# A change to a kernel

A Trainium2 kernel in raw Bass. Each change is traced through the code before it is run; then its result is given, and at the end why.

## The inputs

From the reference program:

~~~python
D_MODEL = 1024
BATCH = 1
SEQ = 256
DEPTH = 1
FOX_HEADS = 8
FOX_HEAD_DIM = 64
FOX_WIDTH = FOX_HEADS * FOX_HEAD_DIM
RET_HEADS = 4
RET_HEAD_DIM = 128
RET_WIDTH = RET_HEADS * RET_HEAD_DIM
MIX_WIDTH = FOX_WIDTH + RET_WIDTH
D_FF = 4 * D_MODEL
Q_BLOCK = 128
RET_CHUNK = 128
ROPE_BASE = 10000.0
EPS = 1e-6
N_MOD = 6
IN_COLS = 4 * FOX_WIDTH + FOX_HEADS + 4 * RET_WIDTH
DEPTH_2 = 2
NSA_HEADS = 8
NSA_KV_GROUPS = 2
NSA_HPG = NSA_HEADS // NSA_KV_GROUPS
NSA_HEAD_DIM = 64
NSA_WIDTH = NSA_HEADS * NSA_HEAD_DIM
NSA_KV_WIDTH = NSA_KV_GROUPS * NSA_HEAD_DIM
NSA_N_KV = 6
CMP_BLOCK = 32
CMP_STRIDE = 16
SEL_BLOCK = 64
SEL_TOP_N = 16
WINDOW = 512
NSA_QBLOCK = 64
POOL_WINDOWS = (2, 4, 8, 16)
POOL_GROUPS = len(POOL_WINDOWS)
POOL_WIDTH = D_MODEL - NSA_WIDTH
POOL_GROUP_DIM = POOL_WIDTH // POOL_GROUPS
A_IN = NSA_WIDTH + NSA_N_KV * NSA_KV_WIDTH + 3 * NSA_HEADS + POOL_WIDTH
GLA_HEADS = 4
GLA_KEY_WIDTH = D_MODEL // 2
GLA_VAL_WIDTH = D_MODEL
GLA_GATE_RANK = 16
def setup_inputs(seed=0):
    out = dict(first_inputs(seed))
    for name, value in second_inputs(seed + 1).items():
        if name != "x":
            out[name + "_2"] = value
    return out
def setup_inputs(seed=0):
    import zlib
    import numpy as np
    out = dict(_drawn_inputs(seed))
    spreads = {}
    factors = {'q_norm_gain': 8.0,
     'k_norm_gain': 8.0,
     'fox_out_gain': 8.0,
     'ret_out_gain': 7.239,
     'a_cmp_pos_2': 7.672,
     'a_cmp_b1_2': 54.69,
     'c_gate_b_2': 5.543}
    for name, (base, spread) in spreads.items():
        noise = np.random.default_rng([zlib.crc32(name.encode()), seed]).standard_normal(out[name].shape)
        drawn = base * np.exp(spread * noise) if base else spread * noise
        out[name] = __import__('jax').numpy.asarray(drawn.astype(out[name].dtype))
    for name, factor in factors.items():
        out[name] = (out[name] * factor).astype(out[name].dtype)
    return out
~~~

## The kernel

This version passes the check below. Parts that the changes do not touch are left out, as marked.

~~~python
from contextlib import ExitStack
import concourse.bass as bass
from concourse import mybir
F32 = mybir.dt.float32
F32R = mybir.dt.float32r
BF16 = mybir.dt.bfloat16
ACT = mybir.ActivationFunctionType
ALU = mybir.AluOpType
AX = mybir.AxisListType.X
P = 128
D = 1024
S = 256
# ... lines 13 to 22 left out
LEAD = 3
# ... lines 24 to 27 left out
MLP_TILES = 4 * MLP_STEPS
# ... lines 29 to 38 left out
T_AIN = T_MLP0 + MLP_TILES
T_AOUT = T_AIN + BLK * len(A_IN)
# ... lines 41 to 85 left out
NCMP = 15
HC = 8 * NCMP
# ... lines 88 to 130 left out
def block_program(nc, dram, out):
    with ExitStack() as ctx:
# ... lines 133 to 144 left out
        proj = sb("proj", [P, NT, 3072])
# ... lines 146 to 179 left out
        nsm = sb("nsm", [64, 258])
# ... lines 181 to 186 left out
        AT = ctx.enter_context(nc.psum_tensor("AT", [P, 4, 512], F32))
# ... lines 188 to 226 left out
        nt_lo, kc_hi = sem("nt_lo"), sem("kc_hi")
        nt_tr, nt_done, kb_done, c_mm, c_z, c_e, c_gel, c2_mm, c2_done, cs_mm, cs_sub, cs_exp, cs_p = [sem(n) for n in (
            "nt_tr", "nt_done", "kb_done", "c_mm", "c_z", "c_e", "c_gel", "c2_mm", "c2_done", "cs_mm", "cs_sub",
# ... lines 230 to 251 left out
        RT_, GVR = 1816, 2840
# ... lines 253 to 261 left out
        GRP = [(0, [0, 1, 2, 3]), (0, [4, 5, 6, 7]), (1, [0, 1]), (1, [2, 3]), (1, [4, 5]), (1, [6, 7])]
        HEAD_ORDER = [0, 1, 4, 5, 2, 3, 6, 7]
        GROUPS = [(br, t, heads) for br in (0, 0, 1) for t, heads in GRP]
        NF = len(GRP)
# ... lines 266 to 287 left out
        def _(sp):
# ... lines 289 to 360 left out
            for b, (col, n) in enumerate(A_IN):
                fetch_block(dram["a_w_in_2"][0], T_AIN + BLK * b, col, n)
# ... lines 363 to 375 left out
        def _(pool):
# ... lines 377 to 382 left out
            def bcast(dst, src):
                return pool.dma_start(dst, src.unsqueeze(0).broadcast_to([P, src.shape[0]]))
# ... lines 385 to 407 left out
            pool.wait_ge(at_mm, NF)
# ... lines 409 to 420 left out
            pool.dma_start(nsm[:, 64:66], dram["a_cmp_b1_2"][0].rearrange("i e -> e i"),
                           allow_slow_non_contiguous=True).then_inc(ld_nsm, 16)
            for c in range(2):
                pool.dma_start(nsm[:, 66 + 64 * c:130 + 64 * c], dram["a_cmp_w2_2"][0][0]).then_inc(ld_nsm, 16)
            pool.dma_start(nsm[:, 194:258], dram["a_cmp_w2_2"][0][1]).then_inc(ld_nsm, 16)
# ... lines 426 to 465 left out
        def _(act):
# ... lines 467 to 472 left out
            def hi_to(s1):
                while nxt[0] <= s1:
                    s = nxt[0]
                    r = raw_of(s)
                    act.wait_ge(raw_full[r % RAW], raw_full_at(r))
                    if s >= SPL:
                        act.wait_ge(w_used, s - SPL + 1)
                    nc.scalar.activation(whi[:, s % SPL, :], raw_slot(r), ACT.Copy).then_inc(hi_done, 1)
                    nxt[0] += 1
            def tiles(s0, s1, after, first=()):
                for s in range(s0, s1):
                    if s - s0 not in first:
                        hi_to(s + LEAD)
                    for step in after.get(s - s0, ()):
                        step()
                    hi_to(s + LEAD)
# ... lines 489 to 506 left out
            def mlp(m, s0):
# ... lines 508 to 523 left out
                hi_to(s0 + 3)
# ... lines 525 to 534 left out
                hi_to(s0 + 7)
# ... lines 536 to 542 left out
                hi_to(s0 + MLP_TILES - (4 if long_tail else 7))
                square_hi(MLP_STEPS - 2)
                hi_to(s0 + MLP_TILES - (2 if long_tail else 3))
                square_hi(MLP_STEPS - 1)
                hi_to(s0 + MLP_TILES - 1)
# ... lines 548 to 584 left out
            hi_to(0)
            h_quarter(0)
            hi_to(2)
# ... lines 588 to 591 left out
            act.dma_start(bfor[:, :], dram["b_forget"].broadcast_to([P, 8])).then_inc(ld_sm, 16)
# ... lines 593 to 596 left out
            for g in range(1, BLK):
                hi_to(FIRST_BLOCKS * g + 1)
                h_quarter(g)
                hi_to(FIRST_BLOCKS * g + 2)
# ... lines 601 to 616 left out
            def minus_cum():
                act.wait_ge(cum_mm, 1)
                act.wait_ge(acc_zero, 4)
                nc.scalar.activation(kT[64:72, :].rearrange("r (h s) -> r h s", h=8),
                                     AT[64:72, 1, 0:S].unsqueeze(1).broadcast_to([8, 8, S]), ACT.Copy,
# ... lines 622 to 643 left out
            def exps(n):
                br, t, heads = GROUPS[n]
                act.wait_ge(at_max, n + 1)
                if n >= 2:
                    act.wait_ge(at_tr, n - 1)
                w = 512 // len(heads)
                for u, h in enumerate(heads):
                    ins = nc.scalar.activation(pr[:, n % 2, u * w:(u + 1) * w], AT[:, S_BANK[n], u * w:(u + 1) * w],
                                               ACT.Exp, bias=nmax[:, n % 2, u:u + 1],
                                               accum_out=rsum[:, t, 8 * br + h:8 * br + h + 1])
                ins.then_inc(at_exp, 1)
# ... lines 655 to 680 left out
            tiles(T_IN, T_OUT, {
# ... lines 682 to 685 left out
                14: [lambda: heads_out(4), lambda: heads_out(5), lambda: exps(0)],
                15: [lambda: heads_out(6), lambda: heads_out(7), lambda: exps(1)],
                16: [lambda: block_out(3, T_IN + 16, FV), lambda: probs_out(0), lambda: exps(2)],
                17: [lambda: probs_out(1), lambda: exps(3)], 18: [lambda: probs_out(2), lambda: exps(4)],
                19: [lambda: probs_out(3), lambda: exps(5), lambda: fox_squares(0)], 20: [lambda: probs_out(4)],
# ... lines 691 to 707 left out
            hi_to(T_MLP0 - 1)
            mod_row_out(4)
            hi_to(T_MLP0)
            sq_half(0, 0)
            hi_to(T_MLP0 + 1)
# ... lines 713 to 717 left out
            hi_to(T_MLP0 + 3)
# ... lines 719 to 722 left out
            hi_to(T_AIN + 1)
            for q in range(4):
                quarter_hi(3, q)
                hi_to(T_AIN + 3) if q == 1 else None
            def keys_twice(src, t):
                nc.scalar.activation(acc[:, KD + 256 * t:KD + 256 * (t + 1)].rearrange("p (g a d) -> p g a d", g=2, a=2),
                                     src.rearrange("p (g d) -> p g d", g=2).unsqueeze(2).broadcast_to([P, 2, 2, 64]), ACT.Copy)
            def queries_out():
                act.wait_ge(w_used, T_AIN + 8)
                for t in range(NT):
                    nc.scalar.activation(
                        acc[:, QD + D * t:QD + D * (t + 1)].rearrange("p (h a d) -> p h a d", h=8, a=2),
                        bank(B_AIN + 1, t).rearrange("p (h d) -> p h d", h=8).unsqueeze(2).broadcast_to([P, 8, 2, 64]),
                        ACT.Copy, scale=0.125).then_inc(bank_free[(B_AIN + 1) % 2], 1)
            def window_out():
                act.wait_ge(w_used, T_AIN + 12)
                for t in range(NT):
                    keys_twice(bank(B_AIN + 2, t)[:, 0:128], t)
                    nc.scalar.activation(proj[:, t, 1152:1304], bank(B_AIN + 2, t)[:, 128:280], ACT.Copy)\
                        .then_inc(bank_free[B_AIN % 2], 1)
            def keys_out():
                act.wait_ge(w_used, T_AIN + 4)
                for t in range(NT):
                    nc.scalar.activation(
                        proj[:, t, KDUP:KDUP + 512].rearrange("p (c a d) -> p c a d", c=4, a=2),
                        bank(B_AIN, t)[:, 0:256].rearrange("p (c d) -> p c d", c=4).unsqueeze(2).broadcast_to([P, 4, 2, 64]),
                        ACT.Copy)
                    keys_twice(bank(B_AIN, t)[:, 256:384], t)
                    nc.scalar.activation(proj[:, t, 896:1024], bank(B_AIN, t)[:, 384:512], ACT.Copy)\
                        .then_inc(bank_free[B_AIN % 2], 1)
            def nt_out(f, dst, n=64):
                act.wait_ge(nt_tr, f + 1)
                b = AT[0:n, 2 if f == 7 else 2 + f % 2, :]
                nc.scalar.activation(dst, b if len(dst.shape) == 2 else b.rearrange("d (h s) -> d h s", h=4),
                                     ACT.Copy).then_inc(nt_done, 1)
            def q_out(f):
                t, j = (f - 3) // 2, (f - 3) % 2
                nt_out(f, q_tile(j, t), P)
            def hidden_bias():
                act.wait_ge(c_mm, 1)
                act.wait_ge(ld_nsm, 80)
                for i in range(2):
                    ins = nc.scalar.activation(gel[:, 0, 30 * i:30 * i + 30], AT[0:64, 0, 32 * i:32 * i + 30], ACT.Identity,
                                               bias=nsm[:, 64 + i:65 + i])
                ins.then_inc(c_z, 1)
            def gelu_exp():
                act.wait_ge(c_e, 1)
                nc.scalar.activation(gel[:, 3, :], gel[:, 2, :], ACT.Exp, scale=-GELU_C).then_inc(c_gel, 1)
            def branch_gates():
                act.wait_ge(bank_free[0], 2 * ((B_AIN + 2) // 2) + 2)
                nc.scalar.activation(proj[:, :, N_GT:N_GT + 24], proj[:, :, N_GT:N_GT + 24], ACT.Exp,
                                     scale=-1.0).then_inc(gate_exp, 1)
            def cmp_exp():
                act.wait_ge(cs_sub, 1)
                nc.scalar.activation(proj[:, 0, CSB:CSB + 240], proj[:, 0, CSB:CSB + 240], ACT.Exp).then_inc(cs_exp, 1)
            def cmp_out():
                act.wait_ge(ct_tr, 1)
                nc.scalar.activation(proj[0:HC, 0, PCT:PCT + S], AT[0:HC, 0, 0:S], ACT.Copy).then_inc(ct_done, 1)
            def u_out():
                act.wait_ge(w_used, T_AIN + 16)
                for t in range(NT):
                    nc.scalar.activation(proj[:, t, N_U:N_U + 512], bank(B_AIN + 3, t), ACT.Copy).then_inc(bank_free[1], 1)
            def means_out():
                for k in range(2):
                    act.wait_ge(pm_mm, k + 1)
                    nc.scalar.activation(proj[:, 1, RT_ + 512 * k:RT_ + 512 * (k + 1)], PJ[:, k, :],
                                         ACT.Copy).then_inc(pm_done, 1)
            def pooled_hi():
                for g in range(4):
                    act.wait_ge(py_mm, g // 2 + 1)
                    nc.scalar.activation(hT_hi[:, 4 + g, :], PJ[:, 2 + g // 2, (g % 2) * S:(g % 2 + 1) * S], ACT.Copy,
                                         scale=pscale[:, g:g + 1]).then_inc(pl_hi, 1)
            def nsa_hi(t):
                act.wait_ge(at_pv, PV_DONE[1][t])
                act.wait_ge(cv_mm, 1)
                act.wait_ge(w_used, T_AOUT)
                nc.scalar.activation(hT_hi[:, 0:4, rows_of(t)], AT[:, NSA_O[t], :].rearrange("p (c s) -> p c s", c=4),
                                     ACT.Copy).then_inc(on_hi, 1)
            tiles(T_AIN, T_AOUT, {
                3: [keys_out],
                4: [lambda f=f: nt_out(f, kT[:, f * 512:(f + 1) * 512], P) for f in range(2)],
# ... lines 804 to 810 stand in the diff
                14: [cmp_out, lambda: exps(10)],
                15: [u_out, lambda: exps(11), means_out, lambda: exps(12), pooled_hi, lambda: exps(13)],
            }, range(12, 15))
            tiles(T_AOUT, T_AOUT + 4, {
                0: [lambda: exps(14)], 1: [lambda: exps(15)], 2: [lambda: exps(16)],
                3: [lambda: nsa_hi(0), lambda: exps(17)],
            }, range(4))
            hi_to(T_MLP1 + 1)
            nsa_hi(1)
            for q in range(4):
                quarter_hi(5, q)
                hi_to(T_MLP1 + 3) if q == 1 else None
            mlp(1, T_MLP1)
            act.wait_ge(ld_gla, 96)
            act.wait_ge(ffT_mm, 1)
            nc.scalar.activation(wsm2[:, :, 0:16], wsm[:, :, :], ACT.Copy).then_inc(wsm_hi_done, 1)
            hi_to(T_CIN + 1)
            for q in range(4):
                hi_to(T_CIN + 1 + q) if q in (1, 2) else None
                quarter_hi(6, q)
            def rank_out():
                act.wait_ge(aT_mm, 1)
                nc.scalar.activation(aT, AT[0:32, 0, 0:S], ACT.Copy).then_inc(aT_done, 1)
            def gla_ln():
                for t in range(NT):
                    act.wait_ge(z_abs, t + 1)
                    ins = nc.scalar.activation(pr[:, t, :], prT[:, t, :], ACT.Exp, scale=-1.0)
                link(ins)
                for t in range(NT):
                    nc.scalar.activation(prT[:, t, :], pr[:, t, :], ACT.Ln, bias=1.0).then_inc(z_ln, 1)
            def gla_exps(t):
                act.wait_ge(b_mm, t + 1)
                a, b, c = GLA_E[t]
                nc.scalar.activation(a, AT[:, 2 * t, :], ACT.Exp).then_inc(eb_done, 1)
                nc.scalar.activation(b, AT[:, 2 * t, :], ACT.Exp, scale=-1.0).then_inc(eb_done, 1)
                nc.scalar.activation(c, AT[:, 2 * t + 1, :], ACT.Exp).then_inc(eb_done, 1)
            def decays():
                act.wait_ge(b_mm, 3)
                nc.scalar.activation(dec[:, :, :].rearrange("p a b -> p (a b)"), AT[:, 0, 0:16], ACT.Exp)\
                    .then_inc(eb_done, 1)
            def g_out(f):
                act.wait_ge(g_tr, f + 1)
                nc.scalar.activation((qT, kT)[f % 2][:, 0:D].rearrange("d (h s) -> d h s", h=4)[:, :, rows_of(f // 2)],
                                     AT[:, (1, 2, 3, 1)[f], :].rearrange("d (h s) -> d h s", h=4),
                                     ACT.Copy).then_inc(g_trd, 1)
            def gla_squares(t):
                act.wait_ge(go_mm, t + 1)
                for h in range(4):
                    c = slice(256 * (h % 2), 256 * (h % 2 + 1))
                    ins = nc.scalar.activation((sc, pr)[t][:, h // 2, c], AT[:, 2 * t + h // 2, c], ACT.Square,
                                               accum_out=stat[:, S_GO + 4 * t + h:S_GO + 4 * t + h + 1])
                ins.then_inc(sq_done, 1)
            r_at = lambda j, t: proj[:, t, 2048 + 512 * j:2048 + 512 * (j + 1)]
            def r_gates(j):
                gate_table() if j == 0 else None
                act.wait_ge(w_used, T_CIN + 20 + 4 * j)
                for t in range(NT):
                    gate(bank(B_CIN + 4 + j, t), r_at(j, t)).then_inc(gt_sig, 1)
            tiles(T_CIN, T_COUT, {
                3: [lambda: block_out(B_CIN, T_CIN + 4, 0, scale=P ** -0.5)], 4: [rank_out],
                5: [gla_ln], 7: [lambda: block_out(B_CIN + 1, T_CIN + 8, 512)],
                8: [lambda: gla_exps(0), lambda: gla_exps(1)], 9: [decays],
                11: [lambda: block_out(B_CIN + 2, T_CIN + 12, 1024)] + [lambda f=f: g_out(f) for f in range(3)],
                12: [lambda: g_out(3)], 15: [lambda: block_out(B_CIN + 3, T_CIN + 16, 1536)],
                19: [lambda: r_gates(0), lambda: gla_squares(0)],
                20: [lambda: gla_squares(1)],
                22: [lambda: quarter_hi(7, 0), lambda: quarter_hi(7, 1)],
                23: [lambda: hi_to(T_CIN + 27), lambda: r_gates(1)],
# ... lines 879 to 882 left out
            hi_to(T_MLP2 + 1)
            for q in range(4):
                quarter_hi(8, q)
                hi_to(T_MLP2 + 3) if q == 1 else None
            mlp(2, T_MLP2)
        @block.vector
        def _(dve):
# ... lines 890 to 896 left out
            wide = lambda a, d: a.unsqueeze(2).broadcast_to([P, a.shape[1], d])
            nxt, last_ada = [0], [-1]
            def lo_to(s1):
                raw_to(W_AT[s1 + 1] if s1 + 1 < T_END else len(RAW_SEQ))
# ... lines 901 to 935 left out
            def tiles(s0, s1, after, first=()):
                for s in range(s0, s1):
                    if s - s0 not in first:
                        raw_to(raw_of(s + LEAD) + 1)
                    for step in after.get(s - s0, ()):
                        step()
                    lo_to(s + LEAD)
# ... lines 943 to 991 left out
            def out_norm(n, pb, s_end, stage):
                lo_to(s_end[1] - 1)
                ln_half(n, pb, 0, 0, s_end)
                lo_to(s_end[1])
                ln_half(n, pb, 0, 1, s_end)
                lo_to(s_end[1] + 1)
# ... lines 998 to 1004 left out
            def mlp(m, s0):
# ... lines 1006 to 1025 left out
                lo_to(s0 + 2)
# ... lines 1027 to 1029 left out
                lo_to(s0 + 3)
                dve.wait_ge(uhi_done, j0 + 1)
                tt(ulo[:, 0, :], AT[:, 3, :], uhi[:, 0, :].bitcast(F32), ALU.subtract).then_inc(ulo_done, 1)
                lo_to(s0 + 6)
                square(1, between=lambda: lo_to(s0 + 7))
# ... lines 1035 to 1040 left out
                if m == 2:
                    lo_to(s0 + MLP_TILES - 4)
                    square(MLP_STEPS - 2)
                    lo_to(s0 + MLP_TILES - 2)
                    square(MLP_STEPS - 1)
                else:
                    lo_to(s0 + MLP_TILES - 7)
                    square(MLP_STEPS - 2, between=lambda: lo_to(s0 + MLP_TILES - 6))
                    lo_to(s0 + MLP_TILES - 4)
                    square(MLP_STEPS - 1, between=lambda: lo_to(s0 + MLP_TILES - 3))
                lo_to(s0 + MLP_TILES - 1)
# ... lines 1052 to 1074 left out
            def ff_start():
                dve.wait_ge(ff_mm, 1)
                lf2 = lambda k: lf[:, k, :].rearrange("p (t h) -> p t h", t=NT)
                link(tt(lf2(0), AT[:, 0, 0:16].rearrange("p (t h) -> p t h", t=NT),
                        bfor[:, :].unsqueeze(1).broadcast_to([P, NT, 8]), ALU.add))
# ... lines 1080 to 1099 left out
            def cum_rows():
                dve.wait_ge(cum_mm, 1)
                dve.wait_ge(ld_sel, 32)
                nc.vector.tensor_copy(qT[96:104, :].rearrange("r (h s) -> r h s", h=8),
                                      AT[96:104, 1, S:2 * S].unsqueeze(1).broadcast_to([8, 8, S])).then_inc(cum_done, 1)
# ... lines 1105 to 1137 left out
            def rotate(b, dst, k):
# ... lines 1139 to 1141 left out
                for t in range(NT):
                    xh = bank(b, t).rearrange("p (h d) -> p h d", h=4)
                    cos = cst[:, C_COS + P * t:C_COS + P * (t + 1)].unsqueeze(1).broadcast_to([P, 4, P])
                    sin = cst[:, C_SIN + P * t:C_SIN + P * (t + 1)].unsqueeze(1).broadcast_to([P, 4, P])
# ... lines 1146 to 1210 left out
                dve.wait_ge(mod_row, 6)
                for j in range(2):
                    h = qT[:, t * D + 512 * j:t * D + 512 * (j + 1)]
                    stt(h, h, rstd[:, c:c + 1], mod(3)[:, half(j)], ALU.mult, ALU.add).then_inc(src_ready, 1)
            dve.wait_ge(mod_row, 4)
            lo_to(T_MLP0 - 1)
            norm2_half(0, 0)
            lo_to(T_MLP0)
            norm2_half(0, 1)
            norm2_end(0, lambda: lo_to(T_MLP0 + 1))
            norm2_half(1, 0, lambda: quarter_lo(2, 0))
            norm2_half(1, 1)
            norm2_end(1, lambda: quarter_lo(2, 1))
            quarter_lo(2, 2)
            quarter_lo(2, 3)
            mlp(0, T_MLP0)
            lo_to(T_AIN + 1)
            dve.wait_ge(mod_row, 8)
            for t in range(NT):
                for h in range(2):
                    add_gated(B_MLP0, t, h, (T_AIN, T_AIN), mod(5)).then_inc(src_ready, 1)
                for j in range(2):
                    quarter_lo(3, 2 * t + j)
                lo_to(T_AIN + 3)
            def block_keys():
                dve.wait_ge(ld_nsa, 48)
                dve.wait_ge(ld_nsm, 80)
                for i in range(2):
                    dve.wait_ge(nt_done, i + 1)
                    for a in range(2):
                        own = slice(64 * a, 64 * a + 64)
                        src = kT[own, i * 512:(i + 1) * 512].rearrange("d (g c j) -> d j g c", g=2, j=16)
                        dst = acc[own, KB + 480 * i:KB + 480 * (i + 1)].rearrange("d (b m g c) -> d b m g c", b=2, m=8, g=2)
                        for b in range(2):
                            pos = acc[own, KPOS + 16 * i + 8 * b:KPOS + 16 * i + 8 * b + 8]
                            ins = tt(dst[:, b], src[:, a::2, :, b:b + NCMP],
                                     pos.unsqueeze(2).unsqueeze(3).broadcast_to([64, 8, 2, NCMP]), ALU.add)
                    ins.then_inc(kb_done, 1)
            def q_low(f):
                t, j = (f - 3) // 2, (f - 3) % 2
                dve.wait_ge(nt_done, f + 1)
                own = q_tile(j, t)[64:P]
                tt(own, AT[64:P, 2 + f % 2, :].rearrange("d (h s) -> d h s", h=4), own.bitcast(F32), ALU.subtract)\
                    .then_inc(nt_lo, 1)
            def k_low(f, br):
                dve.wait_ge(nt_done, f + 1)
                tt(kst[:, K_HI[br] + 1, :], AT[:, 2, :], kst[:, K_HI[br], :].bitcast(F32), ALU.subtract).then_inc(nt_lo, 1)
            def gelu_start():
                dve.wait_ge(c_z, 1)
                link(tt(gel[:, 1, :], gel[:, 0, :], gel[:, 0, :], ALU.mult))
                link(ts(gel[:, 1, :], gel[:, 1, :], 0.044715, 1.0, ALU.mult, ALU.add))
                tt(gel[:, 2, :], gel[:, 1, :], gel[:, 0, :], ALU.mult).then_inc(c_e, 1)
            def gelu_end():
                dve.wait_ge(c_gel, 1)
                link(ts(gel[:, 3, :], gel[:, 3, :], 1.0, None, ALU.add))
                link(nc.vector.reciprocal(gel[:, 4, :], gel[:, 3, :]))
                link(tt(gel[:, 5, :], gel[:, 4, :], gel[:, 0, :], ALU.mult))
                nc.vector.tensor_copy(proj[0:64, 1, GVR:GVR + HC].rearrange("e (g a c) -> e g a c", g=2, a=4),
                                      gel[:, 5, 30:60].rearrange("e (g c) -> e g c", g=2).unsqueeze(2).broadcast_to(
                                          [64, 2, 4, NCMP])).then_inc(c_gel, 1)
            def compressed_out():
                dve.wait_ge(c2_mm, 1)
                kc = AT[:, 0, 64:94].rearrange("p (g c) -> p g c", g=2)
                nc.vector.tensor_copy(kcst[:, :, :, NCMP:16], nhalf[:, 0:4].rearrange("p (a g c) -> p a g c", a=2, g=2))\
                    .then_inc(c2_done, 1)
# ... lines 1276 to 1281 stand in the diff
            gate_of = proj[:, :, N_GT:N_GT + 24].rearrange("p t (h b) -> p t h b", b=3)
            def gates_out():
                dve.wait_ge(gate_exp, 1)
                gt = proj[:, :, N_GT:N_GT + 24]
                link(ts(gt, gt, 1.0, None, ALU.add))
                link(nc.vector.reciprocal(gt, gt))
            csf = proj[:, 0, CSB:CSB + 240]
            cs = csf.rearrange("p (t h c) -> p t h c", t=NT, h=8)
            csr = csf.rearrange("p (r c) -> p r c", c=NCMP)
            m01 = cst[:, C_M01:C_M01 + 30].rearrange("p (t c) -> p t c", t=NT).unsqueeze(2).broadcast_to([P, NT, 8, NCMP])
            mng = cst[:, C_MNG:C_MNG + 30].rearrange("p (t c) -> p t c", t=NT).unsqueeze(2).broadcast_to([P, NT, 8, NCMP])
            def cmp_max():
                dve.wait_ge(cs_mm, 2)
                both = AT[:, 0, :].rearrange("p (t h a c) -> p t h a c", t=NT, h=8, a=2)
                link(nc.vector.tensor_copy(cs, both[:, :, :, 1, 0:NCMP]))
                link(tt(cs, cs, both[:, :, :, 0, 0:NCMP], ALU.add))
                link(tt(cs, cs, m01, ALU.mult))
                link(tt(cs, cs, mng, ALU.add))
                link(nc.vector.tensor_reduce(cred[:, 0, :], csr, AX, ALU.max))
                tt(csr, csr, wide(cred[:, 0, :], NCMP), ALU.subtract).then_inc(cs_sub, 1)
            def cmp_probs():
                dve.wait_ge(cs_exp, 1)
                link(tt(cs, cs, m01, ALU.mult))
                link(nc.vector.tensor_reduce(cred[:, 1, :], csr, AX, ALU.add))
                link(ts(cred[:, 1, :], cred[:, 1, :], 1e-30, None, ALU.max))
                link(nc.vector.reciprocal(cred[:, 2, :], cred[:, 1, :]))
                by_head = cred[:, 2, :].rearrange("p (t h) -> p t h", t=NT)
                link(tt(by_head, by_head, gate_of[:, :, :, 0], ALU.mult))
                tt(csr, csr, wide(cred[:, 2, :], NCMP), ALU.mult).then_inc(cs_p, 1)
            def weigh(n):
                br, t, heads = GROUPS[n]
                dve.wait_ge(at_exp, n + 1)
                h = slice(8 * br + heads[0], 8 * br + heads[-1] + 1)
                v = rinv[:, t, h]
                link(ts(v, rsum[:, t, h], 1e-30, None, ALU.max))
                link(nc.vector.reciprocal(v, v))
                link(tt(v, v, gate_of[:, t, heads[0]:heads[-1] + 1, 1 + br], ALU.mult))
                p_ = pr[:, n % 2, :].rearrange("p (u k) -> p u k", u=len(heads))
                tt(p_, p_, wide(v, 512 // len(heads)), ALU.mult).then_inc(at_w, 1)
            def nsa_lo(t):
                dve.wait_ge(on_hi, t + 1)
                tt(hT_lo[:, 0:4, rows_of(t)], AT[:, NSA_O[t], :].rearrange("p (c s) -> p c s", c=4),
                   hT_hi[:, 0:4, rows_of(t)].bitcast(F32), ALU.subtract).then_inc(on_lo, 1)
            def pooled_lo():
                for g in range(4):
                    dve.wait_ge(pl_hi, 2 * (g // 2) + 2)
                    stt(hT_lo[:, 4 + g, :], PJ[:, 2 + g // 2, (g % 2) * S:(g % 2 + 1) * S], pscale[:, g:g + 1],
                        hT_hi[:, 4 + g, :].bitcast(F32), ALU.mult, ALU.subtract).then_inc(pl_lo, 1)
# ... lines 1330 to 1343 stand in the diff
                2: [lambda: maxima(16), lambda: probs_out(14), lambda: weigh(15)],
                3: [lambda: nsa_lo(0), lambda: maxima(17), lambda: probs_out(15), lambda: weigh(16)],
            }, range(4))
            lo_to(T_AOUT + 7)
            probs_out(16)
            weigh(17)
            lo_to(T_MLP1)
            probs_out(17)
            lo_to(T_MLP1 + 1)
            nsa_lo(1)
            out_norm(0, B_AOUT, (T_AOUT + 6, T_AOUT + 8), 5)
            mlp(1, T_MLP1)
            dve.wait_ge(wsm_hi_done, 2)
            tt(wsm2[:, :, 16:32], wsm[:, :, :], wsm2[:, :, 0:16].bitcast(F32), ALU.subtract).then_inc(wsm_done, 1)
            lo_to(T_CIN + 1)
            for t in range(NT):
                ln_half(1, B_MLP1, t, 0, (T_CIN, T_CIN))
                ln_half(1, B_MLP1, t, 1, (T_CIN, T_CIN))
                lo_to(T_CIN + 3) if t else None
                ln_end(1, t)
                quarter_lo(6, 2 * t)
                quarter_lo(6, 2 * t + 1)
                lo_to(T_CIN + 2)
            la = lambda t: acc[:, LOGA + 512 * t:LOGA + 512 * (t + 1)]
            def gla_abs():
                for t in range(NT):
                    dve.wait_ge(z_mm, t + 1)
                    link(tt(la(t), AT[:, 2 + t, :], acc[:, GB:GB + 512], ALU.add))
                    stt(prT[:, t, :], la(t), -1.0, la(t), ALU.mult, ALU.max).then_inc(z_abs, 1)
            def gla_log():
                for t in range(NT):
                    dve.wait_ge(z_ln, t + 1)
                    stt(la(t), la(t), 0.0, prT[:, t, :], ALU.min, ALU.subtract).then_inc(loga_done, 1)
            def gla_qk():
                for t in range(NT):
                    q, k = proj[:, t, 0:512], proj[:, t, 512:1024]
                    a, b, c = GLA_E[t]
                    dve.wait_ge(eb_done, 3 * t + 3)
                    tt(q, q, a, ALU.mult)
                    link(tt(kT[:, D + 512 * t:D + 512 * (t + 1)], k, c, ALU.mult))
                    tt(k, k, b, ALU.mult).then_inc(kz_done, 1)
            def gla_causal():
                for t in range(NT):
                    dve.wait_ge(ga_mm, t + 1)
                    tt(prT[:, t, :].rearrange("p (h s) -> p h s", h=4),
                       AT[:, 2 + t, :].rearrange("p (h s) -> p h s", h=4),
                       cst[:, C_CAU:C_CAU + P].unsqueeze(1).broadcast_to([P, 4, P]), ALU.mult).then_inc(ga_done, 1)
            st = lambda n, h: acc[:, ST + D * n + 256 * h:ST + D * n + 256 * (h + 1)]
            def state(n):
                dve.wait_ge(eb_done, 7)
                for j in range(2):
                    dve.wait_ge(up_st, 2 * n + j + 1)
                    for h in (2 * j, 2 * j + 1):
                        ups = AT[:, j, 256 * (h % 2):256 * (h % 2 + 1)]
                        if n == 0:
                            ins = nc.vector.tensor_copy(st(0, h), ups)
                        else:
                            ins = stt(st(n, h), st(n - 1, h), dec[:, h, n:n + 1], ups, ALU.mult, ALU.add)
                    ins.then_inc(st_done, 1)
                    dve.wait_ge(st_done, 2 * n + j + 1)
            def gla_var(t):
                dve.wait_ge(sq_done, 14 + t + 1)
                variance(S_GO + 4 * t, 4, 256, LN_EPS)
            r_at = lambda j, t: proj[:, t, 2048 + 512 * j:2048 + 512 * (j + 1)]
            logit = lambda j, t: bank(B_CIN + 4 + j, t)
            out_at = lambda j, t: proj[:, t, half(j)]
            def r_gain(j):
                for t in range(NT):
                    dve.wait_ge(gt_sig, 2 + 2 * j + t + 1)
                    tt(out_at(j, t).rearrange("p (h d) -> p h d", h=2),
                             logit(j, t).rearrange("p (h d) -> p h d", h=2),
                             acc[:, NG:NG + 256].unsqueeze(1).broadcast_to([P, 2, 256]), ALU.mult).then_inc(bank_free[j], 1)
# ... lines 1416 to 1452 left out
        def _(pe):
# ... lines 1454 to 1650 left out
            def softmax_scores(n):
                br, t, heads = GROUPS[n]
                fox = n < NF
                before = [g for g in range(0 if fox else NF, n) if S_BANK[g] == S_BANK[n]]
# ... lines 1655 to 1658 left out
                mm(AT[:, S_BANK[n], :].rearrange("p (u k) -> p u k", u=n_heads)[:, :, kw - P:kw], identb[:, :],
                   negb[:, :].unsqueeze(1).broadcast_to([P, n_heads, P]), start=True, stop=False, skip_group_check=True)
# ... lines 1661 to 1672 left out
            def prob_transposes(n):
# ... lines 1674 to 1676 left out
                if n >= NF:
                    pe.wait_ge(at_w, n - NF + 1)
# ... lines 1679 to 1760 left out
            def turn(f):
                t = f % 2
                pe.wait_ge(at_exp, NF)
# ... lines 1764 to 1772 left out
            def fox_quarters():
                transposes(1, 0, from_proj, [(at_trd, NF)])
# ... lines 1775 to 1832 left out
            mod_sums(0)
            zeros(5)
            for s, (b, i) in enumerate(FIRST):
                if b == FIRST_BLOCKS - 1 and i < BLK - 1:
                    zeros(2, 1)
                    mod_sums(i + 1)
                    zeros(1, 1)
                for t in range(NT):
                    if t == 0:
                        if b == 0:
                            pe.wait_ge(h0_lo, 2 * (i + 1))
                        pe.wait_ge(raw_done, raw_of(T_IN + s) + 1)
                    ins = tile_part(bank(b, t), T_IN + s, t, hT_hi, hT_lo, KPT * i, 512, i == 0, i == BLK - 1)
                ins.then_inc(w_used, 1)
                for step in between.get(s, ()):
                    step()
            for b in range(FIRST_BLOCKS, len(W_IN)):
                for i in range(BLK):
                    tile_of(B_IN + b, T_IN + BLK * b, i)
                    for step in between.get(BLK * b + i, ()):
                        step()
            for q in range(4):
                if q == 0:
                    pe.wait_ge(hTlo_done, units(1) + 2)
                out_first(B_OUT, T_OUT, q)
                if q == 3:
                    shift_row()
                if q == 2:
                    for k in (2, 3):
                        transposes(1, k, from_proj)
            def gated_first():
                busy(3, 4)
                transposes(2, 0, from_q, [(mod_row, 6)])
            out_second(B_OUT, T_OUT, 4, hTlo_done, units(1) + 2, gated_first)
            def gate_f_row():
                mod_bcast(5, 2)
            mlp(0, T_MLP0, B_MLP0, 2, from_q, quarters(3, from_x, (0, 1)), gate_f_row)
            def nsa_transposes(f):
                if f < 3:
                    pe.wait_ge(bank_free[0], 2 * (B_AIN // 2) + 2)
                    srcs = [acc[:, KD + 256 * t + P * g:KD + 256 * t + P * (g + 1)] for g in range(2) for t in range(NT)]
                    if f < 2:
                        srcs = [proj[:, t, KDUP + P * (2 * f + g):KDUP + P * (2 * f + g + 1)] for g in range(2) for t in range(NT)]
                elif f < 7:
                    t, j = (f - 3) // 2, (f - 3) % 2
                    pe.wait_ge(bank_free[1], 2 * ((B_AIN + 1) // 2) + 2)
                    srcs = [acc[:, QD + D * t + P * (4 * j + a):QD + D * t + P * (4 * j + a + 1)] for a in range(4)]
                else:
                    pe.wait_ge(bank_free[0], 2 * ((B_AIN + 2) // 2) + 2)
                    pe.wait_ge(at_trd, NF + 1)
                    srcs = [acc[:, KD + 256 * t + P * g:KD + 256 * t + P * (g + 1)] for g in range(2) for t in range(NT)]
                if 2 <= f < 7:
                    pe.wait_ge(nt_done, f - 1)
                if 4 <= f < 7:
                    pe.wait_ge(nt_lo, f - 3 if f > 4 else 1)
                for c, a in enumerate(srcs):
                    ins = nc.tensor.transpose(AT[:, 2 if f == 7 else 2 + f % 2, c * P:(c + 1) * P], a, ident)
                ins.then_inc(nt_tr, 1)
            def compress():
                for i in range(2):
                    pe.wait_ge(kb_done, i + 1)
                    for m in range(16):
                        ins = mm(AT[0:64, 0, 32 * i:32 * i + 30], acc[:, 1024 * i + 64 * m:1024 * i + 64 * (m + 1)],
                                 acc[:, KB + 480 * i + 30 * m:KB + 480 * i + 30 * (m + 1)], start=m == 0, stop=m == 15)
                ins.then_inc(c_mm, 1)
            def compress2():
                pe.wait_ge(c_gel, 2)
                mm(AT[:, 0, 64:94], nsm[:, 66:194], gel[:, 5, 0:30], start=True, stop=True)
# ... lines 1901 to 1907 stand in the diff
                        c = S * t + 32 * h
                        ins = mm(AT[:, 0, c:c + 32].rearrange("p (a c) -> p a c", a=2), q_stack(h)[:, rows_of(t)],
                                 kcst[:, :, h // 4, :], start=True, stop=True)
                ins.then_inc(cs_mm, 1)
            def cmp_transposes():
                pe.wait_ge(cs_p, 1)
                for t in range(NT):
                    ins = nc.tensor.transpose(AT[0:HC, 0, t * P:(t + 1) * P], proj[:, 0, CSB + HC * t:CSB + HC * (t + 1)],
                                              ident)
                ins.then_inc(ct_tr, 1)
            def started(t, parts, seen=set()):
                new = not parts & {p for u, p in seen if u == t}
                seen.update((t, p) for p in parts)
# ... lines 1921 to 1926 stand in the diff
                                 proj[0:HC, 0, PCT + t * P:PCT + (t + 1) * P], start=started(t, {0, 1}), stop=False,
                                 skip_group_check=True)
                ins.then_inc(cv_mm, 1)
            def nsa_scores(n):
                if n == NF:
                    pe.wait_ge(nt_lo, 3)
                if n == NF + 2:
                    pe.wait_ge(nt_lo, 5)
                if n == NF + 6:
                    pe.wait_ge(nt_lo, 6)
                softmax_scores(n)
            def nsa_probs(n):
                if n == NF + 1:
                    pe.wait_ge(nt_lo, 6)
                prob_transposes(n)
            def nsa_values(n):
                br, t, heads = GROUPS[n]
                pe.wait_ge(at_trd, n + 1)
                if t == 1:
                    pe.wait_ge(ct_done, 1)
                c0 = heads[0] // 2 * P
                v0 = (896, 1152)[br] + 64 * (heads[0] // 4)
                by_parity = prT[:, n % 2, :].rearrange("p (a b s) -> p b a s", b=2, s=P)
                for e in range(2):
                    o = AT[64 * e:64 * e + 64, NSA_O[t], :]
                    if t == 0:
                        ins = mm(o[:, c0:c0 + 2 * P].rearrange("d (a s) -> d a s", a=2), proj[:, 0, v0:v0 + 64],
                                 by_parity[:, e], start=started(t, {e}), stop=br == 1, skip_group_check=True)
                    else:
                        for kt in range(NT):
                            ins = mm(o[:, c0:c0 + P], proj[:, kt, v0:v0 + 64],
                                     prT[:, n % 2, (2 * e + kt) * P:(2 * e + kt + 1) * P], start=started(t, {e}),
                                     stop=br == 1 and kt == 1, skip_group_check=True)
                ins.then_inc(at_pv, 1)
            def pool_bands():
                pe.wait_ge(bank_free[0], 2 * ((B_AIN + 2) // 2) + 2)
                pe.wait_ge(bank_free[1], 2 * ((B_AIN + 3) // 2) + 2)
                pe.wait_ge(ld_tab, 48)
                for g in range(4):
                    o = PJ[:, g // 2, (g % 2) * S:(g % 2 + 1) * S]
                    u = lambda t: proj[:, t, N_U + P * g:N_U + P * (g + 1)]
                    mm(o, u(0), bands[:, 384 * g:384 * g + S], start=True, stop=False)
                    ins = mm(o[:, P:S], u(1), bands[:, 384 * g + S:384 * (g + 1)], start=False, stop=True)
                    if g % 2:
                        ins.then_inc(pm_mm, 1)
            def pool_mix():
                pe.wait_ge(pm_done, 2)
                for g in range(4):
                    ins = mm(PJ[:, 2 + g // 2, (g % 2) * S:(g % 2 + 1) * S], acc[:, POOLW + P * g:POOLW + P * (g + 1)],
                             proj[:, 1, RT_ + S * g:RT_ + S * (g + 1)], start=True, stop=True)
                    if g % 2:
                        ins.then_inc(py_mm, 1)
            S_, T_, V_ = nsa_scores, nsa_probs, nsa_values
            between = {
                4: [lambda: nsa_transposes(0), lambda: nsa_transposes(1)], 5: [lambda: nsa_transposes(2)],
                7: [compress], 8: [lambda: nsa_transposes(3), lambda: nsa_transposes(4)],
                9: [lambda: nsa_transposes(5), lambda: nsa_transposes(6), lambda: S_(6)],
                10: [compress2],
                11: [lambda: S_(7), lambda: cmp_scores((0,))],
                12: [lambda: T_(6), lambda: S_(8), lambda: cmp_scores((1,)), lambda: nsa_transposes(7)],
                13: [lambda: V_(6), lambda: S_(9), lambda: T_(7)],
                14: [lambda: V_(7), cmp_transposes, lambda: T_(8), lambda: S_(10)],
                15: [cmp_values, lambda: V_(8), lambda: T_(9), lambda: S_(11), pool_bands, lambda: V_(9), lambda: T_(10), lambda: S_(12),
                     pool_mix, lambda: V_(10), lambda: T_(11), lambda: S_(13)],
            }
            mixer(B_AIN, T_AIN, 3, quarters(3, from_x, (2, 3), [(mod_row, 8)]), [n for _, n in A_IN], between)
            between = {0: [lambda: V_(11), lambda: T_(12), lambda: S_(14)],
                       1: [lambda: V_(12), lambda: T_(13), lambda: S_(15)],
                       2: [lambda: V_(13), lambda: T_(14), lambda: S_(16)],
                       3: [lambda: V_(14), lambda: T_(15), lambda: S_(17)]}
            for q in range(4):
                if q == 0:
                    pe.wait_ge(pl_lo, 4)
                out_first(B_AOUT, T_AOUT, q, hT_hi[:, 4:8, :], hT_lo[:, 4:8, :])
                for step in between[q]:
                    step()
            pe.wait_ge(on_lo, 1)
            out_tile(B_AOUT, T_AOUT, 0, 0, 0)
            V_(15)
            T_(16)
            out_tile(B_AOUT, T_AOUT, 0, 0, 1)
            out_tile(B_AOUT, T_AOUT, 0, 0, 2)
            V_(16)
            T_(17)
            out_tile(B_AOUT, T_AOUT, 0, 0, 3)
            V_(17)
            out_second(B_AOUT, T_AOUT, 0, on_lo, 0, quarters(5, from_x, (0,), [(on_lo, 2)]), 1)
# ... lines 2014 to 2119 left out
~~~

## The check

Each version is built for the chip and then run in the instruction-level simulator with its race detector on. The run must end, and the outputs must be finite and agree with the reference within bounds. A version can fail by a data race, a semaphore race, a deadlock, NaN or inf, wrong values, a read of memory that it has not written, or a refusal by the build. The simulator fills memory that was never written with NaN and refuses most reads of bytes that still belong to an earlier tile.

## Change 1, to the kernel above

~~~diff
--- before.py
+++ after.py
@@ -804,7 +804,7 @@
                 5: [lambda: nt_out(2, kst[:, K_HI[0], :], P)],
                 7: [queries_out, hidden_bias],
                 8: [lambda f=f: q_out(f) for f in (3, 4)] + [gelu_exp],
-                9: [lambda f=f: q_out(f) for f in (5, 6)] + [lambda: exps(6)],
+                9: [lambda f=f: q_out(f) for f in (5, 6)] + [lambda: hi_to(T_AIN + 10 + LEAD), lambda: exps(6)],
                 11: [window_out, branch_gates, lambda: exps(7)],
                 12: [lambda: exps(8)],
                 13: [lambda: nt_out(7, kst[:, K_HI[1], :], P), cmp_exp, lambda: exps(9)],
@@ -1276,6 +1276,7 @@
                 nc.vector.tensor_copy(kcst[:, 0, :, 0:NCMP], kc).then_inc(kc_hi, 1)
                 dve.wait_ge(kc_hi, 1)
                 tt(kcst[:, 1, :, 0:NCMP], kc, kcst[:, 0, :, 0:NCMP].bitcast(F32), ALU.subtract).then_inc(c2_done, 1)
+            def compressed_values():
                 tt(proj[0:HC, 0, VCB:VCB + 512].rearrange("r (h d) -> r h d", h=8),
                    AT[0:HC, 0, 96:160].unsqueeze(1).broadcast_to([HC, 8, 64]),
                    cst[0:HC, C_HM:C_HM + 8].unsqueeze(2).broadcast_to([HC, 8, 64]), ALU.mult).then_inc(c2_done, 1)
@@ -1330,14 +1331,14 @@
             tiles(T_AIN, T_AOUT, {
                 5: [block_keys, lambda: k_low(2, 0)], 7: [gelu_start], 8: [lambda: q_low(3), lambda: q_low(4), gelu_end],
                 9: [lambda: q_low(5), lambda: maxima(6), lambda: q_low(6)],
-                10: [compressed_out],
+                10: [compressed_out, lambda: lo_to(T_AIN + 10 + LEAD), compressed_values],
                 11: [gates_out, lambda: weigh(6), lambda: maxima(7)],
                 12: [lambda: maxima(8), lambda: probs_out(6), lambda: weigh(7), cmp_max],
                 13: [lambda: k_low(7, 1), lambda: maxima(9), lambda: probs_out(7), cmp_probs, lambda: weigh(8)],
                 14: [lambda: maxima(10), lambda: probs_out(8), lambda: weigh(9)],
                 15: [lambda: maxima(11), lambda: probs_out(9), lambda: weigh(10), lambda: maxima(12), lambda: probs_out(10),
                      lambda: weigh(11), pooled_lo, lambda: maxima(13), lambda: probs_out(11), lambda: weigh(12)],
-            }, range(12, 15))
+            }, (10, 12, 13, 14))
             tiles(T_AOUT, T_AOUT + 4, {
                 0: [lambda: maxima(14), lambda: probs_out(12), lambda: weigh(13)],
                 1: [lambda: maxima(15), lambda: probs_out(13), lambda: weigh(14)],
@@ -1901,7 +1902,7 @@
                 mm(AT[0:HC, 0, 96:160], proj[0:64, 1, GVR:GVR + HC], nsm[:, 194:258], start=True, stop=True)\
                     .then_inc(c2_mm, 1)
             def cmp_scores(tiles):
-                pe.wait_ge(c2_done, 3)
+                pe.wait_ge(c2_done, 2)
                 for t in tiles:
                     pe.wait_ge(nt_lo, 3 + 2 * t)
                     for h in range(8):
@@ -1921,6 +1922,7 @@
                 return new
             def cmp_values():
                 pe.wait_ge(ct_done, 1)
+                pe.wait_ge(c2_done, 3)
                 for t in range(NT):
                     for c in range(4):
                         ins = mm(AT[:, NSA_O[t], c * P:(c + 1) * P], proj[0:HC, 0, VCB + c * P:VCB + (c + 1) * P],
~~~

### Trace

1. Diff in order.
 - ACT, step 9 of `tiles(T_AIN, T_AOUT, ...)`: `hi_to(T_AIN + 10 + LEAD)` (tile T_AIN+13) is inserted after `q_out(5)` and `q_out(6)` and before `exps(6)`; it touches `whi`, `raw_full`, `w_used`, `hi_done`.
 - DVE: `compressed_out` is cut after the `kcst[:, 1]` subtraction. The multiply that reads `AT[0:HC, 0, 96:160]` and writes `proj[0:HC, 0, VCB:VCB+512]` becomes `compressed_values`.
 - DVE, step 10: `compressed_out`, `lo_to(T_AIN + 13)`, `compressed_values`; the `first` set becomes `(10, 12, 13, 14)`.
 - PE: `cmp_scores` waits `c2_done` 2 instead of 3.
 - PE: `cmp_values` gains `pe.wait_ge(c2_done, 3)`.

2. Can the earlier ACT conversion starve `exps(6)`? `hi_to` is guarded by `nxt[0] <= s1`. Step 9's opening `hi_to` has reached T_AIN+12, so one tile, T_AIN+13, is converted. It waits `w_used >= s - SPL + 1`, with SPL in an omitted line. `q_out(6)`, just before it, waits `nt_tr` 7, raised by PE's `nsa_transposes(6)` in `between[9]`, after tile 9 was used. Progress further along PE at `S_(6)` needs `nt_lo` 3, from DVE's q_low calls, not from `exps(6)`. No cycle is visible. Step 10's later `hi_to` calls then find the tile done.

3. DVE loop bookkeeping. At s=9 the closing call is `lo_to(T_AIN+12)`. At s=10 the opening `raw_to` is skipped; `compressed_out` runs, then `lo_to(T_AIN+13)`, then `compressed_values`, and the closing `lo_to` has nothing left. At s=11 `raw_to` for tile 14 now comes before `gates_out`. Each tile is still converted once and in order. The body of `raw_to`, which `lo_to` calls, is omitted; nothing printed gives a cycle.

4. Counts of `c2_done`. The `nhalf` copy gives 1, the subtraction 2, and the values multiply 3, all on DVE and in that order. The wait at 2 therefore covers both halves of `kcst`, including column NCMP. The scores have their `kcst` operand. The probability-value matmuls read VCB behind the new wait at 3. Those data reads are closed.

5. The old wait at 3 also covered a PSUM read. Does `cmp_scores` write where `compressed_values` reads? The output is `AT[:, 0, c:c + 32]` with `c = S * t + 32 * h`. For t=0, h=0 it is columns 0..31; h=3 gives 96..127; h=4 gives 128..159; h=7 gives 224..255. The values product was placed by `compress2` at `AT[0:HC, 0, 96:160]`, so h=3 and h=4 overwrite precisely those 64 columns on partitions 0..119. Even h=0 writes the same bank and quadrants. The Trainium skill's PSUM page states that a TensorE write and a VectorE read in one bank and quadrant at the same time is a collision, whatever the columns.

6. Could another wait order the multiply before the scores? PE after `compress2` takes tile T_AIN+11, whose low half was finished at DVE step 8 (8+3=11). Then comes `S_(7)`: its printed conditions concern groups sharing `S_BANK`, and the latest earlier NSA group is 6, whose `maxima(6)` is at DVE step 9, before the multiply. Some waits in `softmax_scores` are omitted, but group 7's own DVE work starts in step 11 and follows its scores. Next is `cmp_scores((0,))`, with `c2_done` 2 and `nt_lo` 3; `nt_lo` 3 is met by `k_low(2, 0)`, `q_low(3)`, `q_low(4)`, before step 10. No printed wait there depends on the third `c2_done`, and the new wait on it, in `cmp_values`, is at step 15.

7. Does the inserted `lo_to(T_AIN+13)` supply the order by accident? It precedes the multiply on DVE, so PE waiting for tile 13 would still not wait for the multiply, and PE reaches the scores right after tile 11. It lengthens the gap between count 2 and the multiply, which gives PE time to write.

8. Remaining places. `cmp_max` waits `cs_mm` 2, and DVE runs it after the multiply, so its reads are unaffected. `cmp_scores((1,))` writes columns 256..511 of the same bank and comes after `T_(6)`, which waits `at_w` 1 from `weigh(6)` in step 11, behind the multiply; the second half is ordered, the first is not.

9. Weighing: the first score matmuls and the VectorE read of `AT[0:HC, 0, 96:160]` are unordered and touch the same PSUM bytes. Wrong values would follow if PE writes first, but the race detector should report the missing order earlier. No deadlock or illegal operand was found. Forecast: a data race on PSUM bank 0.

Verdict before the run: it fails with a data race (chance of passing: 5 in 100).

### Result

The version failed with a data race.

~~~text
PsumBankConflict: PSUM bank conflict (core 0): PE WRITE(AT) and the earlier DVE READ(AT) both use PSUM bank 4, partitions 0-31, and nothing orders them: the earlier instruction is DVE instruction #380 and engine PE is only synchronized with DVE instructions through #378.
Prior Instruction I-3650 : DVE TensorTensor out=[dt.float32@proj_set+1816:[[6144, 120], [1, 512]]] in=[dt.float32@AT_set+96:[[2048, 120], [0, 8], [1, 64]], dt.float32@cst_set+572:[[1100, 120], [1, 8], [0, 64]]] op=AluOpType.mult  update:S[c2_done]++1
Current Instruction I-6644 :  PE Matmult wait:S[nt_lo]>=3 out=[dt.float32@AT_set:[[2048, 128], [1, 32]]] in=[dt.float32r@kcst_set:[[64, 128], [32, 2], [1, 16]], dt.float32r@uhi_set:[[1024, 128], [1, 128]]] start_tensor_calc=True stop_tensor_calc=True tile_size=(128, 128) tile_position=(0, 0) 
~~~

## Trying a fix

Steps 5 and 6 found this: DVE #380 is the multiply reading `AT_set+96`, and the bank 4 PE write is the first score matmul. PE is ordered only through #378. `cmp_scores` must wait for count 3; the wait in `cmp_values` comes too late.

~~~diff
--- before.py
+++ after.py
@@ -1903,5 +1903,5 @@
                     .then_inc(c2_mm, 1)
             def cmp_scores(tiles):
-                pe.wait_ge(c2_done, 2)
+                pe.wait_ge(c2_done, 3)
                 for t in tiles:
                     pe.wait_ge(nt_lo, 3 + 2 * t)
~~~

Count 3 is raised by the multiply itself, so every score write follows its read. The deferred multiply and both moved conversions stay. The new risk is a cycle: PE now waits after tile 11 for DVE's `lo_to(T_AIN + 10 + LEAD)`. ACT converts tile T_AIN+13 before `exps(6)`, and that conversion should need only earlier tiles, though `SPL` and the body of `raw_to` are left out. A pass is likely. Chance of passing: 90 in 100.

The patched version passed the check.

The pass confirms that the restored count closes the reported pair and that no cycle arises in the simulator; the patched version was not run on a chip. It cures the fault, since even the first score matmul needs this order. It gives up the overlap of scores with the multiply. The deferred multiply and the moved conversions stay. `cmp_values` keeps a wait for 3 that is now redundant. The forecast guessed at `SPL` and `raw_to`.

## Why change 1 failed

The rule is that two engines must not access one PSUM bank in one partition quadrant at the same time, even at disjoint columns; it comes from the PSUM page of the Trainium skill. Before the change, the wait for `c2_done` 3 kept every `cmp_scores` matmul behind the multiply. On a chip, overlapping accesses would raise an error and could corrupt the read, and h=3 or h=4 could overwrite the product first.

The trace in hindsight. Steps 5 and 6 decided it: the shared bank, and no printed wait on the third `c2_done` ahead of the first `cmp_scores`.

Step 3 is false in "now comes before `gates_out`": 11 was not in `range(12, 15)` either, so that order in step 11 is unchanged.

Step 9 is false in "PSUM bank 0" as a physical bank: the message gives another number for what is index 0 of `AT`. Its "touch the same PSUM bytes" does not hold for the reported pair: columns 0..31 are written and 96..159 read. It holds for h=3 and h=4; step 5 had already noted that h=0 shares only the bank and quadrants.

Step 2 is inexact in "from DVE's q_low calls": the first of the three `nt_lo` counts comes from `k_low(2, 0)`, as step 6 says.

Steps 2, 3 and 6 rested partly on left-out lines (`SPL`, `raw_to`, waits in `softmax_scores`). The failing run settles step 6: no hidden wait ordered the pair. The pass of the patched version shows no cycle from the inserted conversions.

To carry over. When a semaphore wait is lowered because its data operand is ready earlier, check what else the old count covered, above all a pending PSUM read in the bank and quadrant that the waiter will write, even at other columns.
